# A change to a kernel

A Trainium2 kernel in Tile for eight cores. Each change is traced through the code before it is run; then its result is given, and at the end why.

## The inputs

From the reference program:

~~~python
D_MODEL = 2048
BATCH = 1
SEQ = 512
DEPTH = 1
CHUNK = 64
Q_BLOCK = 128
D_MIX = D_MODEL
FOX_WIDTH = D_MIX // 2
GLA_WIDTH = D_MIX - FOX_WIDTH
FOX_HEAD_DIM = 128
FOX_HEADS = FOX_WIDTH // FOX_HEAD_DIM
GLA_HEADS = 4
GLA_DV = GLA_WIDTH // GLA_HEADS
GLA_DK = GLA_DV // 2
GLA_KEY_WIDTH = GLA_HEADS * GLA_DK
GLA_GATE_RANK = 16
GLA_GATE_TEMP = 16.0
D_FF = 4 * D_MODEL
N_MOD = 6
EPS = 1e-6
IN_SIZES = (FOX_WIDTH, FOX_WIDTH, FOX_WIDTH, FOX_HEADS,
            GLA_KEY_WIDTH, GLA_KEY_WIDTH, GLA_WIDTH, GLA_GATE_RANK, GLA_WIDTH)
IN_OFFSETS = tuple(int(o) for o in np.cumsum(IN_SIZES)[:-1])
D_IN_PROJ = int(sum(IN_SIZES))
kernel_name = "hymba_fox_gla_sandwich_adaln_block"
_drawn_inputs = setup_float32
def setup_float32(seed: int = 0) -> dict:
    key = jax.random.key(0)
    ks = jax.random.split(key, 20)
    nrm = lambda k, shape, s: jax.random.normal(k, shape, jnp.float32) * s
    gain = lambda k, shape: 1.0 + nrm(k, shape, 0.02)
    L = DEPTH
    return {
        "x": nrm(ks[0], (BATCH, SEQ, D_MODEL), 1.0),
        "c": nrm(ks[1], (BATCH, D_MODEL), 1.0),
        "w_ada": nrm(ks[2], (L, D_MODEL, N_MOD * D_MODEL), 0.5 * D_MODEL ** -0.5),
        "b_ada": nrm(ks[3], (L, N_MOD * D_MODEL), 0.02),
        "g_pre_mix": gain(ks[4], (L, D_MODEL)),
        "g_post_mix": gain(ks[5], (L, D_MODEL)),
        "w_in": nrm(ks[6], (L, D_MODEL, D_IN_PROJ), D_MODEL ** -0.5),
        "b_fgate": 2.0 + nrm(ks[7], (L, FOX_HEADS), 0.1),
        "w_gla_a2": nrm(ks[8], (L, GLA_GATE_RANK, GLA_KEY_WIDTH), GLA_GATE_RANK ** -0.5),
        "b_gla_a2": nrm(ks[9], (L, GLA_KEY_WIDTH), 0.02),
        "g_fox_out": gain(ks[10], (L, FOX_HEADS, FOX_HEAD_DIM)),
        "g_gla_out": gain(ks[11], (L, GLA_HEADS, GLA_DV)),
        "w_out": nrm(ks[12], (L, D_MIX, D_MODEL), D_MIX ** -0.5),
        "g_pre_mlp": gain(ks[13], (L, D_MODEL)),
        "g_post_mlp": gain(ks[14], (L, D_MODEL)),
        "w_mlp_in": nrm(ks[15], (L, D_MODEL, D_FF), D_MODEL ** -0.5),
        "w_mlp_out": nrm(ks[16], (L, D_FF, D_MODEL), D_FF ** -0.5),
    }
def setup_float32(seed=0):
    import zlib
    import numpy as np
    out = dict(_drawn_inputs(seed))
    spreads = {}
    factors = {'g_pre_mix': 6.624,
     'g_post_mix': 21.421,
     'b_fgate': 6.149,
     'b_gla_a2': 8.0,
     'g_fox_out': 200.0,
     'g_gla_out': 70.855,
     'g_pre_mlp': 84.828,
     'g_post_mlp': 106.097}
    for name, (base, spread) in spreads.items():
        noise = np.random.default_rng([zlib.crc32(name.encode()), seed]).standard_normal(out[name].shape)
        drawn = base * np.exp(spread * noise) if base else spread * noise
        out[name] = __import__('jax').numpy.asarray(drawn.astype(out[name].dtype))
    for name, factor in factors.items():
        out[name] = (out[name] * factor).astype(out[name].dtype)
    return out
def setup_inputs():
    return {k: jnp.asarray(v).astype(jnp.bfloat16) for k, v in setup_float32(0).items()}
~~~

## The kernel

This version passes the check below. Parts that the changes do not touch are left out, as marked.

~~~python
import numpy as np
import ml_dtypes
import concourse.bass as bass
import concourse.tile as tile
from concourse import mybir
BF = mybir.dt.bfloat16
F16 = mybir.dt.float16
F32 = mybir.dt.float32
AF = mybir.ActivationFunctionType
ALU = mybir.AluOpType
GROUPS = [list(range(8))]
EPS = 1e-6
# ... lines 13 to 20 left out
def _consts():
# ... lines 22 to 27 left out
            bf[16 * r + t, 256 + t] = 1.0
            bf[16 * r + t, 288 + 16 + t] = 1.0
    f = np.zeros((128, 514), np.float32)
    f[:, 0:128] = (q[:, None] <= q[None, :])
    f[:, 128:256] = 1.0
    f[:, 256:384] = (q[:, None] // 64 == q[None, :] // 64) & (q[:, None] > q[None, :])
    f[:, 384] = (q < 64)
    f[:, 385] = (q >= 64)
    f[:, 386:514] = (q[:, None] % 32 == q[None, :] % 32)
    o = np.zeros((36, 132), np.float32)
    for row in range(36):
        j = row % 4
        o[row, j] = 1.0
        o[row, 4 + 32 * j:36 + 32 * j] = 1.0
    pair = np.zeros((8, 8), np.float32)
    for p in range(8):
        for r in range(8):
            pair[p, r] = float(p // 2 == r // 2)
    return bf.astype(ml_dtypes.bfloat16), f, o, pair
def kernel(tc: tile.TileContext, ins: dict, outs: list) -> None:
    nc = tc.nc
    out = outs[0]
# ... lines 50 to 54 left out
    pid = nc.partition_id()
# ... lines 56 to 58 left out
    from contextlib import ExitStack
    es = ExitStack()
    with es:
        pool = es.enter_context(tc.tile_pool(name="main", bufs=1))
        big = es.enter_context(tc.tile_pool(name="big", bufs=1))
        wk = es.enter_context(tc.tile_pool(name="wk", bufs=2))
        sm = es.enter_context(tc.tile_pool(name="sm", bufs=4))
        cm = es.enter_context(tc.tile_pool(name="cm", bufs=2))
# ... lines 67 to 71 left out
        def psum_fill(shape, dt=F32):
            return pfill.tile(shape, dt, name="ps_fill", tag="ps_fill")
        def psum_at(shape, dt=F32):
            return pat.tile(shape, dt, name="ps_at", tag="ps_at")
        chain = []
        streams = iter(range(1, 40))
        def ld(dst, src_, depth=4, after=None):
            ins_ = nc.sync.dma_start(out=dst, in_=src_).ins
            if after is not None:
                tc.add_manual_dep(ins_, after.name, SYNC, reason="leave the queues to the exchange")
            if len(chain) >= depth:
                tc.add_manual_dep(ins_, chain[-depth].name, SYNC, reason="bounded load queue")
            chain.append(ins_)
        def rearr(ap, pat_, **kw):
            return ap.rearrange(pat_, **kw)
        t_cb = pool.tile([128, 320], BF, name="t_cb")
        t_cf = pool.tile([128, 514], F32, name="t_cf")
        t_oh = pool.tile([36, 132], F16, name="t_oh")
        crow = pool.tile([128, 2], BF, name="crow")
        gpre_r = pool.tile([16, 128], BF, name="gpre_r")
        bada = ins["b_ada"][0].rearrange("(m j c) -> j m c", m=6, j=4)
        padaA = cm.tile([36, 2, 512], F16, name="padaA", tag="ag")
        g_id = pid // 2
        a2 = pool.tile([17, 128], BF, name="a2")
        gcol = pool.tile([128, 2], BF, name="gcol")
        fb = pool.tile([128, 1], BF, name="fb")
        pairm = pool.tile([8, 1], F32, name="pairm")
        x_res = pool.tile([128, 2, 512], BF, name="x_res")
        def ap_of(ap, dims, off=0):
            return bass.AP(ap.tensor, ap.offset + off, dims)
        sl = nc.scalar.dma_start
        with nc.allow_non_contiguous_dma(reason="parameter vectors"):
            nc.sync.dma_start(out=crow[:], in_=ins["c"][0:1, :].rearrange("o (k p) -> p (o k)", p=128))
            sl(out=t_oh[:], in_=d_co[:])
            sl(out=gpre_r[:], in_=ins["g_pre_mix"][0].rearrange("(k p) -> k p", p=128))
        nc.gpsimd.dma_start(out=padaA[32:36, :, :], in_=bada[:, 0:2, :])
# ... lines 108 to 119 stand in the diff
        load_ada(1)
        ld(x_t[0][:], xv[:, 0, :], depth=8)
        ld(x_t[1][:], xv[:, 1, :], depth=8)
        ident = t_cb[:, 0:128]
        ident16 = pool.tile([128, 128], F16, name="ident16")
        maskp = t_cb[:, 128:256]
        sel = [t_cb[:, 256:288], t_cb[:, 288:320]]
        triones = t_cf[:, 0:256]
        tri = t_cf[:, 0:128]
        onesf = t_cf[:, 128:256]
# ... lines 130 to 132 left out
        oh = t_oh[:, 0:4]
        eps_t = pool.tile([128, 1], F32, name="eps_t")
        nc.vector.memset(eps_t[:], EPS)
        ones16 = pool.tile([128, 128], F16, name="ones16")
        nc.vector.memset(ones16[:], 1.0)
        cf = pool.tile([128, 2], F32, name="cf")
        ce = pool.tile([128, 2], F32, name="ce")
        cact = pool.tile([128, 2, 32], BF, name="cact")
# ... lines 141 to 144 left out
        with tc.issue_after(exp_c.ins), nc.allow_non_contiguous_dma(reason="parameter vectors"):
# ... lines 146 to 161 left out
        def ada_gather(dst, src_):
            with tc.collective(replica_groups=GROUPS, shared_outs=[dst[0:32]], sems=1, stream=next(streams)) as cc:
                inc = cc.remote_dma_broadcast_einops(
                    dst[0:32], src_[0:128:32], remote_sem=cc.sems[0], repeat="R j m c -> S (R j) m c")
                cc.wait_inc(cc.sems[0], inc, acquire=[dst[0:32]])
# ... lines 167 to 170 left out
        w_in = ins["w_in"][0]
        wTG = big_tile(64, [128, 16, 272], "wTG")
        wTF = big_tile(0, [128, 16, 129], "wTF")
        wF = {n: big_tile(48 + 4 * i, [128, 16, 128], "w" + n) for i, n in enumerate(("gq", "fq", "fk", "gr"))}
        def load_cols(dst, off, width, **kw):
            ld(dst, w_in[:, bass.ds(off, width)].rearrange("(k p) c -> p k c", p=128), **kw)
        ld(t_cf[:], d_cf[:], depth=8)
        load_cols(wTG[:, :, 256:272], 5128, 16, depth=8)
        load_cols(wTG[:, :, 0:128], g_id * 128 + 3592, 128, after=last_mod)
        load_cols(wTG[:, :, 128:256], pid * 128 + 4104, 128)
        load_cols(wF["gq"][:], g_id * 128 + 3080, 128)
        with nc.allow_non_contiguous_dma(reason="forget gate column"):
            load_cols(wTF[:, :, 128:129], pid + 3072, 1)
# ... lines 184 to 198 stand in the diff
            nc.scalar.activation(tmp[:], ssq, AF.Ln, bias=eps_t[:], scale=1.0 / n)
            nc.scalar.activation(dst, tmp[:], AF.Exp, scale=-0.5)
        xn_of = {}
        def x_tile(c):
            ssq = sm.tile([128, 2], F32, name="ssq2")
            xn = wk.tile([128, 2048], F16, name="xn", tag="b4")
            junk = xn[:].bitcast(BF)
            nc.scalar.activation(junk[:, 0:1024], x_t[c][:, 0:1024], AF.Square, accum_out=ssq[:, 0:1])
            nc.vector.tensor_tensor_reduce(junk[:, 1024:2048], x_t[c][:, 1024:2048], x_t[c][:, 1024:2048], 1.0, 0.0,
                                           ALU.mult, ALU.add, ssq[:, 1:2])
            rs = sm.tile([128, 1], F32, name="rs")
            nc.vector.tensor_scalar(rs[:], ssq[:, 1:2], 1.0 / 2048, EPS, ALU.mult, ALU.add)
            nc.scalar.activation(rs[:], ssq[:, 0:1], AF.Ln, bias=rs[:], scale=1.0 / 2048)
            nc.scalar.activation(rs[:], rs[:], AF.Exp, scale=-0.5)
            nc.vector.tensor_scalar(xn[:], x_t[c][:], rs[:], None, ALU.mult)
            xn_of[c] = xn
        pg = psum_at([128, 16], BF)
# ... lines 216 to 223 left out
        done = {}
        active = []
        clock = [0.0]
        def start(name, gen, ready=0.0):
            active.append([name, gen, max(ready, 0.0), ()])
        def run(until=None):
            while active and (until is None or until not in done):
                t = clock[0]
                pick, soonest = None, None
                for u in active:
                    if any(n not in done for n in u[3]):
                        continue
                    r = max([u[2]] + [done[n] for n in u[3]])
                    if r <= t:
                        pick = u
                        break
                    if soonest is None or r < soonest:
                        soonest = r
                if pick is None:
                    assert soonest is not None, [u[0] for u in active]
                    clock[0] = soonest
                    continue
                pick[3] = ()
                try:
                    y = next(pick[1])
                    if y[0] == "at":
                        pick[2] = y[1]
                    elif y[0] == "need":
                        pick[2], pick[3] = 0.0, y[1]
                    else:
                        clock[0] += y[0]
                        pick[2] = clock[0] + y[1]
                except StopIteration:
                    done[pick[0]] = max(pick[2], clock[0])
                    active.remove(pick)
# ... lines 259 to 262 left out
        def scale_shift(pt, g, hf):
            for kk in range(4):
                k = 4 * g + kk
                g1, s1 = gs[:, k // 4, k % 4:k % 4 + 1], sh[:, k // 4, k % 4:k % 4 + 1]
                src_ = pt[:, kk].rearrange("p a b -> p (a b)")
                if k % 2 == 0:
                    nc.vector.tensor_scalar(xnT[hf][:, k, :], src_, g1, s1, ALU.mult, ALU.add)
                else:
                    nc.scalar.activation(xnT[hf][:, k, :], src_, AF.Identity, bias=s1, scale=g1)
        def mod_a():
            pts = [(psum_fill if g < 3 else psum_at)([128, 4, 2, 128], F16) for g in range(4)]
            for g in range(4):
                transposes(pts[g], g, 0, 0)
            pc = psum_at([128, 2, 4, 4])
# ... lines 277 to 279 left out
            nc.vector.scalar_tensor_tensor(gs[:], pc[:, 1].rearrange("p b j -> p j b"), 1.0, gpre_c[:], ALU.add, ALU.mult)
            nc.vector.tensor_copy(sh[:], pc[:, 0].rearrange("p b j -> p j b"))
            for g in range(4):
                transposes(pts[g], g, 0, 1)
            for g in range(4):
                scale_shift(pts[g], g, 0)
# ... lines 286 to 292 stand in the diff
                transposes(pt, g, 1, 1)
                scale_shift(pt, g, 1)
                yield (0.5, 0.2)
            yield (0.0, 0.8)
        fqT = pool.tile([128, 512], F32, name="fqT")
        fkT = pool.tile([128, 512], F32, name="fkT")
        gqT = pool.tile([128, 512], BF, name="gqT")
        fv = pool.tile([128, 4, 128], BF, name="fv")
        ffc = pool.tile([128, 4], F32, name="ffc")
        gkm = pool.tile([128, 2, 4, 128], BF, name="gkm")
        gv = pool.tile([128, 4, 128], BF, name="gv")
        ga_b = pool.tile([128, 4, 16], BF, name="ga_b")
        silT = pool.tile([128, 512], F32, name="silT")
# ... lines 306 to 312 stand in the diff
        def accumulate(ps, lhs, rhs, n):
            for k in range(16):
                nc.tensor.matmul(ps, lhs(k), rhs(k), start=(k == 0), stop=(k == 15))
                if k % 4 == 3 and k < 15:
# ... lines 317 to 319 left out
        def proj_tg(c, at):
            yield ("need", ("mod%d" % (c // 2),))
            yield ("at", at)
            ps = psum_fill([128, 272])
            yield from accumulate(ps[:], lambda k: tok(c, k), lambda k: wTG[:, k, :], 272)
            nc.vector.tensor_copy(ga_b[:, c, :], ps[:, 256:272])
            for i in range(2):
                nc.scalar.mul(gkm[:, i, c, :], ps[:, 0:128], chunk_ind[:, i:i + 1])
            nc.vector.tensor_copy(gv[:, c, :], ps[:, 128:256])
            yield (0.56, 0.4)
        def proj_tf(c, at):
            yield ("need", ("mod%d" % (c // 2),))
            yield ("at", at)
            ps = psum_fill([128, 129])
            yield from accumulate(ps[:], lambda k: tok(c, k), lambda k: wTF[:, k, :], 129)
            nc.vector.tensor_copy(ffc[:, c:c + 1], ps[:, 128:129])
            nc.scalar.copy(fv[:, c, :], ps[:, 0:128])
            yield (0.27, 0.4)
        def proj_f(n, hf, at):
            yield ("need", ("mod%d" % hf,))
            yield ("at", at)
            ps = psum_fill([128, 256])
            yield from accumulate(ps[:], lambda k: wF[n][:, k, :], lambda k: xnT[hf][:, k, :], 256)
            tk = slice(256 * hf, 256 * hf + 256)
            if n == "gq":
                nc.scalar.mul(gqT[:, tk], ps[:], 128.0 ** -0.5)
            elif n == "fq":
                nc.scalar.mul(fqT[:, tk], ps[:], -(128.0 ** -0.5))
            elif n == "fk":
# ... lines 349 to 357 stand in the diff
            a = wk.tile(shape, F32, name=nm)
            nc.scalar.activation(a[:], z, AF.Abs)
            nc.scalar.activation(a[:], a[:], AF.Exp, scale=-1.0)
            nc.scalar.activation(a[:], a[:], AF.Ln, bias=1.0)
            nc.vector.scalar_tensor_tensor(dst, z, 0.0, a[:], ALU.min, ALU.subtract)
        gla_recv = pool.tile([8, 2, 256], F32, name="gla_recv")
        gla_row = pool.tile([1, 2, 256], F32, name="gla_row")
        def gla(hf):
            yield ("need", tuple("tg%d" % (2 * hf + i) for i in range(2)))
            pga = psum_at([16, 256], BF)
# ... lines 368 to 371 left out
            pz = psum_at([128, 256])
            for i in range(2):
                nc.tensor.matmul(pz[:, 128 * i:128 * i + 128], gaT[:, hf, 128 * i:128 * i + 128], a2[:], start=True, stop=True)
            la = wk.tile([128, 256], F32, name="la", bufs=1)
            log_sigmoid(la[:], pz[:], [128, 256], "lsg")
            yield (0.15, 2.1)
            pd = psum_at([128, 260])
# ... lines 379 to 384 left out
            for i in range(2):
                nc.vector.tensor_tensor(kd[:, i, :], dec[:, 0:256],
                                        gkm[:, i, 2 * hf:2 * hf + 2, :].rearrange("p c k -> p (c k)"), ALU.mult)
            yield (0.6, 1.3)
            pu = psum_at([128, 4, 128])
# ... lines 390 to 392 left out
            for n in range(4):
                if hf == 0 and n == 0:
                    nc.vector.tensor_copy(stf[:, 0, :], pu[:, 0, :])
                else:
                    prev = stf[:, n - 1, :]  if n else stf[:, 3, :]
                    nc.vector.scalar_tensor_tensor(stf[:, n, :], prev, dec[:, 256 + n:257 + n], pu[:, n, :],
                                                   ALU.mult, ALU.add)
            st_b = wk.tile([128, 4, 128], BF, name="st_b", bufs=1)
            nc.scalar.copy(st_b[:], stf[:])
            yield (0.3, 2.2)
            yield ("need", ("gq%d" % hf,))
            po = psum_at([128, 256])
            for n in range(4):
                t0 = 256 * hf + 64 * n
# ... lines 407 to 413 stand in the diff
            nc.vector.tensor_copy(gla_row[:, hf, :], pr[:])
            with tc.collective(replica_groups=GROUPS, shared_outs=[gla_recv[:, hf, :]], sems=1, stream=next(streams)) as cc:
# ... lines 416 to 432 stand in the diff
            yield (0.0, 1.8)
            z = sm.tile([128, 2], F32, name="ffz")
            nc.vector.tensor_scalar(z[:], ffc[:, 2 * hf:2 * hf + 2], fb[:], None, ALU.add)
            log_sigmoid(lf[:, 2 * hf:2 * hf + 2], z[:], [128, 2], "lsf")
            lb = []
            for i in range(2):
                t = wk.tile([128, 128], F32, name=f"lfb{i}")
                nc.vector.tensor_scalar(t[:], onesf, lf[:, 2 * hf + i:2 * hf + i + 1], None, ALU.mult)
                lb.append(t)
            ps = psum_at([128, 256])
            nc.tensor.matmul(ps[:], lb[0][:], triones, start=True, stop=(False))
            nc.tensor.matmul(ps[:, 128:256], lb[1][:], tri, start=False, stop=(hf == 0))
            if hf == 0:
                nc.vector.tensor_tensor(lfb_sum[:], lb[0][:], lb[1][:], ALU.add)
            else:
                for i in range(2):
                    nc.tensor.matmul(ps[:, 128 * i:128 * i + 128], lfb_sum[:], onesf, start=False, stop=(i == 1))
            nc.vector.tensor_copy(cumb[:, 256 * hf:256 * hf + 256], ps[:])
            yield (0.8 + 0.5 * hf, 0.5)
        def fox(hf):
            yield ("need", ("cum%d" % hf, "fq%d" % hf, "fk%d" % hf))
            cs = (2 * hf, 2 * hf + 1)
            ps_, pTs = [], []
            for c in cs:
                n = 128 * (c + 1)
                ps = psum_at([128, 512])
                nc.tensor.matmul(ps[:, 0:n], fqT[:, 128 * c:128 * c + 128], fkT[:, 0:n], start=True, stop=False)
                nc.tensor.matmul(ps[:, n - 128:n], ident, maskp, start=False, stop=True)
                lg = wk.tile([128, 512], F32, name="lg", tag="f512", bufs=4)
                mn = sm.tile([128, 1], F32, name="mn")
                nc.vector.tensor_tensor_reduce(lg[:, 0:n], ps[:, 0:n], cumb[:, 0:n], 1.0, 3.0e38, ALU.add, ALU.min, mn[:])
                p = wk.tile([128, 512], F16, name="p")
                nc.scalar.activation(p[:, 0:n], lg[:, 0:n], AF.Exp, bias=mn[:], scale=-1.0)
# ... lines 466 to 468 left out
            for i, c in enumerate(cs):
                ppt = psum_at([128, 4, 128], F16)
                for kb in range(c + 1):
                    nc.tensor.transpose(ppt[:, kb, :], ps_[i][:, 128 * kb:128 * kb + 128], ident16[:])
                pT = wk.tile([128, 4, 128], F16, name="pT")
                nc.vector.tensor_copy(pT[:, 0:c + 1, :], ppt[:, 0:c + 1, :])
# ... lines 475 to 500 stand in the diff
        gg = pool.tile([128, 512], F32, name="gg")
        grow = big_tile(5, [128, 3, 512], "grow")
        x1 = pool.tile([128, 2, 512], F32, name="x1")
        def load_rows():
            for i, nm in enumerate(("g_post_mix", "g_pre_mlp", "g_post_mlp")):
                nc.sync.dma_start(out=grow[:, i, :],
                                  in_=ins[nm][0].rearrange("(j c) -> j c", j=4).unsqueeze(1).to_broadcast([4, 32, 512]))
            xr = ins["x"][0].rearrange("(h i r t) (j c) -> r h j i t c", h=2, i=2, r=8, j=4)
            for hf in range(2):
                for j in range(4):
                    nc.sync.dma_start(out=x_res[32 * j:32 * j + 32, hf, :],
                                      in_=xr[bass.ds(pid, 1), hf, j].rearrange("o i t c -> (o i) t c"))
        def rest_of_ada():
            ada_sR = cm.tile([128, 4, 512], F16, name="ada_sR", tag="ag")
# ... lines 515 to 522 stand in the diff
            yield (0.0, 6.0)
            for m, dst in ((2, gm), (3, sf), (4, gf), (5, gg)):
                ps = psum_at([128, 512])
                for j in range(4):
                    nc.tensor.matmul(ps[32 * j:32 * j + 32, :], t_oh[:, 4 + 32 * j:36 + 32 * j], padaR[:, m - 2, :],
                                     start=True, stop=True)
                if m == 3:
                    nc.vector.tensor_copy(dst[:], ps[:])
                elif m == 4:
                    nc.vector.scalar_tensor_tensor(dst[:], ps[:], 1.0, grow[:, 1, :], ALU.add, ALU.mult)
# ... lines 533 to 548 stand in the diff
                cc.wait_inc(cc.sems[0], inc, acquire=[yr[:]])
            res[c] = yr
        def sum_rows(yrs):
            ps = psum_at([128, 512])
            for i, yr in enumerate(yrs):
                for j in range(4):
                    nc.tensor.matmul(ps[32 * j:32 * j + 32, :], sel[i], yr[:, 512 * j:512 * j + 512], start=(i == 0), stop=(i == 1))
            return ps
        def row_rstd(src_, out_):
            sq = wk.tile([128, 512], F32, name="sq512", tag="f512", bufs=4)
            ssq = sm.tile([128, 1], F32, name="ssq")
            nc.scalar.activation(sq[:], src_, AF.Square, accum_out=ssq[:])
            yield (0.0, 1.0)
            pq = psum_at([128, 1])
            nc.tensor.matmul(pq[:], m4, ssq[:], start=True, stop=True)
            rs = sm.tile([128, 1], F32, name="rs")
            rstd_of(rs[:], pq[:], 2048)
            out_.append(rs)
        y_of = {}
# ... lines 568 to 579 stand in the diff
            yield ("need", ("mix%d" % hf, "ada"))
# ... lines 581 to 598 stand in the diff
            h2s = wk.tile([128, 512], BF, name="h2s")
            nc.scalar.copy(h2s[:], pt[:].rearrange("p a b -> p (a b)"))
            h2T = cm.tile([128, 8, 512], BF, name="h2T", tag="ag")
            with tc.collective(replica_groups=GROUPS, shared_outs=[h2T[:]], sems=1, stream=next(streams)) as cc:
                inc = cc.remote_dma_broadcast_einops(h2T[:], h2s[:], remote_sem=cc.sems[0], repeat="R p c -> S p R c")
                cc.wait_inc(cc.sems[0], inc, acquire=[h2T[:]])
            h2_of[hf] = h2T
            yield (0.3, 6.0)
        w1 = []
# ... lines 608 to 614 stand in the diff
                w1.append(t)
        def load_w2():
            w2v = ins["w_mlp_out"][0].rearrange("(k p) d -> p k d", p=128)
            for h in range(2):
                t = big_tile(32 + 16 * h, [128, 4, 2048], f"w2_{h}")
                for q in range(4):
                    ld(t[:, q, :], w2v[:, 4 * h + q, :], depth=2)
                w2.append(t)
        z_of = {}
        def mlp_in(hf, at, hid):
            yield ("need", ("mid%d" % hf,))
            yield ("at", at)
            h2T = h2_of[hf]
            for f in range(8):
                ps = psum_fill([128, 256])
                for k in range(16):
                    j, b = k // 4, k % 4
                    nc.tensor.matmul(ps[:], w1[k // 8][:, k % 8, 128 * f:128 * f + 128],
                                     h2T[:, :, 128 * b + 32 * j:128 * b + 32 * j + 32], start=(k == 0), stop=(k == 15))
                    if k % 4 == 3 and k < 15:
                        yield (0.53, 0.0)
                rv = ps[:].rearrange("p (R c t) -> p R c t", R=8, c=2)
                ov = hid[:, f, :].rearrange("p (c R t) -> p R c t", R=8, c=2)
                r = wk.tile([128, 256], F32, name="relu")
                nc.scalar.activation(r[:], ps[:], AF.Relu)
                nc.vector.tensor_tensor(ov, r[:].rearrange("p (R c t) -> p R c t", R=8, c=2), rv, ALU.mult)
                yield (0.53, 0.0)
            yield (0.0, 0.9)
        def mlp_out(hf, at, hid):
            yield ("need", ("in%d" % hf,))
            yield ("at", at)
            for c in (0, 1):
                def mm(ps, j, c=c):
                    for f in range(8):
                        nc.tensor.matmul(ps[:], hid[:, f, 128 * c:128 * c + 128], w2[f // 4][:, f % 4, 512 * j:512 * j + 512],
# ... lines 650 to 703 stand in the diff
        start("tg2", proj_tg(2, 0.0))
        start("tg3", proj_tg(3, 0.0))
        start("gq1", proj_f("gq", 1, 0.0))
        start("tf2", proj_tf(2, 0.0))
        start("tf3", proj_tf(3, 0.0))
# ... lines 709 to 721 stand in the diff
        start("out1", mlp_out(1, 0.0, hids[1]))
        run()
~~~

## The check

Each version is built for the chip and then run in the instruction-level simulator with its race detector on. The run must end, and the outputs must be finite and agree with the reference within bounds. A version can fail by a data race, a semaphore race, a deadlock, NaN or inf, wrong values, a read of memory that it has not written, or a refusal by the build. The simulator fills memory that was never written with NaN and refuses most reads of bytes that still belong to an earlier tile. Tile gives a tile its slot at its first write; tiles of one tag take their slots in the order in which the code first writes them, while other ready work may be reordered; a deadlock over slots is found when the kernel is built. The race detector takes semaphore waits and drains, with what follows from them, as order. Queue order serves between TensorE's matmuls and transposes, except in the row-tile case below; on another engine it does not order a compute instruction's write after an earlier compute instruction's read, whatever the distance. It also counts as data races, when nothing orders them, two engines on one PSUM bank and 32-partition quadrant, reads included; two matmuls from different row tiles of one tiling mode into one bank and quadrant; and two Pool instructions in which different Q7 cores both read or both write the same 16 partitions, the cores being counted from each operand's start partition. A wait on an engine's compute instruction covers its earlier compute instructions. Most reads of SBUF or PSUM bytes last written under another tensor's name are refused, padding included.

## Change 1, to the kernel above

~~~diff
--- before.py
+++ after.py
@@ -108,12 +108,12 @@
         wada = ins["w_ada"][0].rearrange("(k p) n -> p k n", p=128)
         xv = ins["x"][0].rearrange("(c p) d -> p c d", p=128)
         ada_w = {}
-        ada_at = {0: 0, 1: 8, 2: 73, 3: 81, 4: 73, 5: 81}
+        ada_at = {0: 0, 1: 8, 2: 73, 3: 81, 4: 16, 5: 24}
         def load_ada(m):
             t = big_tile(ada_at[m], [128, 2, 2048], f"ada{m}")
             for q in range(2):
                 ld(t[:, :, q * 1024:(q + 1) * 1024], wada[:, :, m * 2048 + q * 1024:m * 2048 + (q + 1) * 1024],
-                   depth=8 if m < 2 else 3)
+                   depth=8 if m < 2 else 2)
             ada_w[m] = t
         x_t = [big_tile(16 + 4 * c, [128, 2048], f"x_t{c}") for c in range(4)]
         load_ada(0)
@@ -184,15 +184,12 @@
         load_cols(wTF[:, :, 0:128], pid * 128 + 2048, 128)
         load_cols(wF["fq"][:], pid * 128, 128)
         load_cols(wF["fk"][:], pid * 128 + 1024, 128)
-        ld(x_t[2][:], xv[:, 2, :])
-        ld(x_t[3][:], xv[:, 3, :])
-        load_cols(wF["gr"][:], pid * 128 + 5144, 128)
+        load_cols(wF["gr"][:], pid * 128 + 5144, 128, depth=3)
+        ld(x_t[2][:], xv[:, 2, :], depth=3)
+        ld(x_t[3][:], xv[:, 3, :], depth=3)
         wo = big_tile(8, [128, 2, 2048], "wo")
-        ld(wo[:, 0, :], ins["w_out"][0][bass.ds(pid * 128, 128), :])
-        ld(wo[:, 1, :], ins["w_out"][0][bass.ds(pid * 128 + 1024, 128), :])
-        pairB = pool.tile([8, 128], F32, name="pairB")
-        nc.vector.memset(pairB[:], 1.0)
-        nc.vector.tensor_scalar(pairB[:], pairB[:], pairm[:], None, ALU.mult)
+        ld(wo[:, 0, :], ins["w_out"][0][bass.ds(pid * 128, 128), :], depth=2)
+        ld(wo[:, 1, :], ins["w_out"][0][bass.ds(pid * 128 + 1024, 128), :], depth=2)
         xnT = [big_tile(32 + 8 * h, [128, 16, 256], f"xnT{h}") for h in range(2)]
         def rstd_of(dst, ssq, n):
             tmp = sm.tile([128, 1], F32, name="rs_tmp")
@@ -286,7 +283,10 @@
             clock[0] = 19.0
             yield (0.0, 0.0)
         def mod_b():
-            yield ("at", 41.0)
+            yield ("at", 41.5)
+            x_tile(2)
+            x_tile(3)
+            yield (0.0, 3.0)
             for g in range(4):
                 pt = psum_fill([128, 4, 2, 128], F16)
                 transposes(pt, g, 1, 0)
@@ -306,7 +306,8 @@
         lf = pool.tile([128, 4], F32, name="lf")
         cumb = pool.tile([128, 512], F32, name="cumb")
         catT = pool.tile([128, 2, 512], BF, name="catT")
-        o_gla = pool.tile([128, 2, 256], F32, name="o_gla")
+        rs_g = pool.tile([128, 4], F32, name="rs_g")
+        rs_f = pool.tile([128, 4], F32, name="rs_f")
         gaT = pool.tile([17, 2, 256], BF, name="gaT")
         nc.vector.memset(gaT[:], 1.0)
         stf = pool.tile([128, 4, 128], F32, name="stf")
@@ -349,9 +350,8 @@
                 nc.vector.tensor_copy(fkT[:, tk], ps[:])
             else:
                 e = wk.tile([128, 256], F32, name="sil_e")
-                nc.scalar.activation(e[:], ps[:], AF.Exp, scale=-1.0)
-                nc.vector.tensor_scalar(e[:], e[:], 1.0, None, ALU.add)
-                nc.vector.reciprocal(e[:], e[:])
+                log_sigmoid(e[:], ps[:], [128, 256], "lsg")
+                nc.scalar.activation(e[:], e[:], AF.Exp)
                 nc.vector.tensor_tensor(silT[:, tk], e[:], ps[:], ALU.mult)
             yield (0.53, 0.6)
         def log_sigmoid(dst, z, shape, nm):
@@ -407,7 +407,8 @@
                 nc.tensor.matmul(po[:, 64 * n:64 * n + 64], st_b[:, n, :], gqT[:, t0:t0 + 64], start=True, stop=True)
             sq = wk.tile([128, 256], F32, name="sq")
             nc.scalar.activation(sq[:], po[:], AF.Square)
-            nc.vector.tensor_copy(o_gla[:, hf, :], po[:])
+            og_ = wk.tile([128, 256], F32, name="rs256")
+            nc.vector.tensor_scalar(og_[:], po[:], gcol[:, 1:2], None, ALU.mult)
             yield (0.25, 0.6)
             pr = psum_at([1, 256])
             nc.tensor.matmul(pr[:], onesf[:, 0:1], sq[:], start=True, stop=True)
@@ -416,17 +417,20 @@
                 inc = cc.remote_dma_broadcast_einops(
                     gla_recv[:, hf, :], gla_row[:, hf, :], remote_sem=cc.sems[0], repeat="R o c -> S (R o) c")
                 cc.wait_inc(cc.sems[0], inc, acquire=[gla_recv[:, hf, :]])
-            yield (0.5, 6.0)
+            yield (0.5, 0.0)
             yield ("need", ("gr%d" % hf,))
-            tk = slice(256 * hf, 256 * hf + 256)
-            pq = psum_at([128, 256])
-            nc.tensor.matmul(pq[:], pairB[:], gla_recv[:, hf, :], start=True, stop=True)
-            rs = wk.tile([128, 256], F32, name="rs256")
-            nc.scalar.activation(rs[:], pq[:], AF.Ln, bias=eps_t[:], scale=1.0 / 256.0)
-            nc.scalar.activation(rs[:], rs[:], AF.Exp, scale=-0.5)
-            nc.vector.scalar_tensor_tensor(rs[:], o_gla[:, hf, :], gcol[:, 1:2], rs[:], ALU.mult, ALU.mult)
-            nc.vector.tensor_tensor(catT[:, 1, tk], rs[:], silT[:, tk], ALU.mult)
-            yield (0.6, 2.0)
+            nc.vector.tensor_tensor(catT[:, 1, 256 * hf:256 * hf + 256], og_[:], silT[:, 256 * hf:256 * hf + 256], ALU.mult)
+            yield (0.0, 0.6)
+        def gla_rs(hf):
+            yield ("need", ("gla%d" % hf,))
+            yield (0.0, 6.0)
+            pq = psum_at([128, 2])
+            for i in range(2):
+                nc.tensor.matmul(pq[:, i:i + 1], gla_recv[:, hf, 128 * i:128 * i + 128], pairm[:], start=True, stop=True)
+            tmp = sm.tile([128, 2], F32, name="rs2")
+            nc.scalar.activation(tmp[:], pq[:], AF.Ln, bias=eps_t[:], scale=1.0 / 256.0)
+            nc.scalar.activation(rs_g[:, 2 * hf:2 * hf + 2], tmp[:], AF.Exp, scale=-0.5)
+            yield (0.1, 0.5)
         lfb_sum = pool.tile([128, 128], F32, name="lfb_sum")
         def fox_cum(hf):
             yield ("need", tuple("tf%d" % (2 * hf + i) for i in range(2)))
@@ -475,26 +479,25 @@
                 pTs.append(pT)
                 yield (0.07 * (c + 1), 0.3 if i == 0 else 0.6)
             po = psum_at([128, 2, 128])
-            pl = psum_at([128, 2, 128])
             for i, c in enumerate(cs):
                 for kb in range(c + 1):
                     nc.tensor.matmul(po[:, i, :], fv[:, kb, :], pTs[i][:, kb, :], start=(kb == 0), stop=(kb == c))
+            pov = po[:].rearrange("p a b -> p (a b)")
+            nc.vector.tensor_scalar(catT[:, 0, 256 * hf:256 * hf + 256], pov, gcol[:, 0:1], None, ALU.mult)
+            sq = wk.tile([128, 256], F32, name="sq")
+            nc.scalar.activation(sq[:], pov, AF.Square)
+            yield (0.2 + 0.3 * hf, 0.5)
+            pss = psum_at([128, 4])
             for i, c in enumerate(cs):
+                nc.tensor.matmul(pss[:, i:i + 1], sq[:, 128 * i:128 * i + 128], onesf[:, 0:1], start=True, stop=True)
                 for kb in range(c + 1):
-                    nc.tensor.matmul(pl[:, i, :], ones16[:], pTs[i][:, kb, :], start=(kb == 0), stop=(kb == c))
-            sq = wk.tile([128, 256], F32, name="sq")
-            nc.scalar.activation(sq[:], po[:].rearrange("p a b -> p (a b)"), AF.Square)
-            rs = wk.tile([128, 256], F32, name="rs256")
-            nc.scalar.activation(rs[:], pl[:].rearrange("p a b -> p (a b)"), AF.Square, scale=(128.0 * EPS) ** 0.5)
-            yield (0.4 + 0.5 * hf, 0.6)
-            pss = psum_at([128, 256])
-            nc.tensor.matmul(pss[:], onesf, sq[:], start=True, stop=True)
-            nc.vector.tensor_tensor(rs[:], rs[:], pss[:], ALU.add)
-            nc.scalar.activation(rs[:], rs[:], AF.Ln, scale=1.0 / 128.0)
-            nc.scalar.activation(rs[:], rs[:], AF.Exp, scale=-0.5)
-            nc.vector.scalar_tensor_tensor(catT[:, 0, 256 * hf:256 * hf + 256], po[:].rearrange("p a b -> p (a b)"),
-                                           gcol[:, 0:1], rs[:], ALU.mult, ALU.mult)
-            yield (0.55, 2.2)
+                    nc.tensor.matmul(pss[:, 2 + i:3 + i], pTs[i][:, kb, :], ones16[:, 0:1], start=(kb == 0), stop=(kb == c))
+            l2 = sm.tile([128, 2], F32, name="rs2")
+            nc.scalar.activation(l2[:], pss[:, 2:4], AF.Square, scale=(128.0 * EPS) ** 0.5)
+            nc.vector.tensor_tensor(l2[:], l2[:], pss[:, 0:2], ALU.add)
+            nc.scalar.activation(l2[:], l2[:], AF.Ln, scale=1.0 / 128.0)
+            nc.scalar.activation(rs_f[:, 2 * hf:2 * hf + 2], l2[:], AF.Exp, scale=-0.5)
+            yield (0.3, 0.0)
         gm = pool.tile([128, 512], F32, name="gm")
         gf = pool.tile([128, 512], F32, name="gf")
         sf = pool.tile([128, 512], F32, name="sf")
@@ -515,8 +518,9 @@
             padaR = cm.tile([36, 4, 512], F16, name="padaR", tag="ag")
             nc.gpsimd.dma_start(out=padaR[32:36, :, :], in_=bada[:, 2:6, :])
             for m in range(2, 6):
+                load_ada(m)
+            for m in range(2, 6):
                 yield ("at", ADA_AT[m])
-                load_ada(m)
                 ada_mod(m, ada_sR[:, m - 2, :])
                 yield (0.6, 0.0)
             ada_gather(padaR, ada_sR)
@@ -533,16 +537,7 @@
                 else:
                     nc.vector.tensor_tensor(dst[:], ps[:], grow[:, 0 if m == 2 else 2, :], ALU.mult)
                 yield (0.35, 0.3)
-        def scatter_rows(c, mm, cost, res):
-            y = wk.tile([128, 2048], BF, name="y_part", tag="b4")
-            for j in range(4):
-                ps = psum_fill([128, 512])
-                yield from mm(ps, j)
-                if j % 2 == 0:
-                    nc.vector.tensor_copy(y[:, 512 * j:512 * j + 512], ps[:])
-                else:
-                    nc.scalar.copy(y[:, 512 * j:512 * j + 512], ps[:])
-                yield (cost, 0.0)
+        def scatter(c, y, res):
             yr = cm.tile([128, 2048], BF, name=f"y_recv{c % 2}", bufs=1)
             with tc.collective(replica_groups=GROUPS, shared_outs=[yr[:]], sems=1, stream=next(streams)) as cc:
                 inc = cc.remote_dma_broadcast_einops(yr[:], y[:], remote_sem=cc.sems[0], rearrange="R (S t) c -> S (R t) c")
@@ -568,12 +563,19 @@
         def mix_out(hf):
             yield ("need", ("gla%d" % hf, "fox%d" % hf))
             for c in (2 * hf, 2 * hf + 1):
-                def mm(ps, j, c=c):
-                    for i in range(2):
-                        nc.tensor.matmul(ps[:], catT[:, i, 128 * c:128 * c + 128], wo[:, i, 512 * j:512 * j + 512],
-                                         start=(i == 0), stop=(i == 1))
-                    yield (0.0, 0.0)
-                yield from scatter_rows(c, mm, 0.55, y_of)
+                y = wk.tile([128, 2048], BF, name="y_part", tag="b4")
+                tk = slice(128 * c, 128 * c + 128)
+                for j in range(4):
+                    cj = slice(512 * j, 512 * j + 512)
+                    ps0 = psum_fill([128, 512])
+                    nc.tensor.matmul(ps0[:], catT[:, 0, tk], wo[:, 0, cj], start=True, stop=True)
+                    ps1 = psum_at([128, 512])
+                    nc.tensor.matmul(ps1[:], catT[:, 1, tk], wo[:, 1, cj], start=True, stop=True)
+                    y0 = wk.tile([128, 512], F32, name="y0", tag="f512", bufs=4)
+                    nc.scalar.mul(y0[:], ps0[:], rs_f[:, c:c + 1])
+                    nc.vector.scalar_tensor_tensor(y[:, cj], ps1[:], rs_g[:, c:c + 1], y0[:], ALU.mult, ALU.add)
+                    yield (0.55, 0.15)
+                scatter(c, y, y_of)
             yield (0.0, 6.0)
         h2_of = {}
         def mid(hf):
@@ -581,18 +583,17 @@
             ps = sum_rows([y_of[2 * hf], y_of[2 * hf + 1]])
             yield (0.6, 0.0)
             r = []
+            yg = wk.tile([128, 512], F32, name="h2f", tag="f512", bufs=4)
+            nc.vector.tensor_tensor(yg[:], ps[:], gm[:], ALU.mult)
             yield from row_rstd(ps[:], r)
-            rs = r[0]
-            nc.vector.scalar_tensor_tensor(x1[:, hf, :], ps[:], rs[:], gm[:], ALU.mult, ALU.mult)
-            nc.vector.tensor_tensor(x1[:, hf, :], x1[:, hf, :], x_res[:, hf, :], ALU.add)
-            yield (0.1, 2.4)
-            yield from row_rstd(x1[:, hf, :], r)
-            rs2 = r[1]
+            nc.vector.scalar_tensor_tensor(x1[:, hf, :], yg[:], r[0][:], x_res[:, hf, :], ALU.mult, ALU.add)
+            yield (0.1, 1.8)
             h2f = wk.tile([128, 512], F32, name="h2f", tag="f512", bufs=4)
             h2 = wk.tile([128, 512], BF, name="h2")
-            nc.vector.scalar_tensor_tensor(h2f[:], x1[:, hf, :], rs2[:], gf[:], ALU.mult, ALU.mult)
-            nc.vector.tensor_tensor(h2[:], h2f[:], sf[:], ALU.add)
-            yield (0.1, 2.2)
+            yield from row_rstd(x1[:, hf, :], r)
+            nc.vector.tensor_tensor(h2f[:], x1[:, hf, :], gf[:], ALU.mult)
+            nc.vector.scalar_tensor_tensor(h2[:], h2f[:], r[1][:], sf[:], ALU.mult, ALU.add)
+            yield (0.1, 1.5)
             pt = psum_at([128, 4, 128], BF)
             for cc_ in range(4):
                 nc.tensor.transpose(pt[:, cc_, :], h2[:, 128 * cc_:128 * cc_ + 128], ident)
@@ -608,7 +609,7 @@
         w2 = []
         def load_w1():
             w1v = ins["w_mlp_in"][0].rearrange("(k p) f -> p k f", p=128)
-            for h, kb in ((0, 16), (1, 73)):
+            for h, kb in ((0, 73), (1, 16)):
                 t = big_tile(kb, [128, 8, 1024], f"w1_{h}")
                 for q in range(4):
                     ld(t[:, 2 * q:2 * q + 2, :], w1v[:, 8 * h + 2 * q:8 * h + 2 * q + 2, :], depth=2)
@@ -650,54 +651,66 @@
                                          start=(f == 0), stop=(f == 7))
                         if f in (1, 3, 5):
                             yield (0.53, 0.0)
-                yield from scatter_rows(2 * hf + c, mm, 0.53, z_of)
+                y = wk.tile([128, 2048], BF, name="y_part", tag="b4")
+                for j in range(4):
+                    ps = psum_fill([128, 512])
+                    yield from mm(ps, j)
+                    if j % 2 == 0:
+                        nc.vector.tensor_copy(y[:, 512 * j:512 * j + 512], ps[:])
+                    else:
+                        nc.scalar.copy(y[:, 512 * j:512 * j + 512], ps[:])
+                    yield (0.53, 0.0)
+                scatter(2 * hf + c, y, z_of)
+                done["z%d" % (2 * hf + c)] = clock[0] + 5.5
             yield (0.0, 5.5)
-        def final(hf):
-            yield ("need", ("out%d" % hf,))
-            ps = sum_rows([z_of[2 * hf], z_of[2 * hf + 1]])
-            yield (0.6, 0.0)
+        def final(c):
+            hf, ci = c // 2, c % 2
+            yield ("need", ("z%d" % c,))
+            ps = psum_at([128, 512])
+            for j in range(4):
+                nc.tensor.matmul(ps[32 * j:32 * j + 32, :], sel[ci], z_of[c][:, 512 * j:512 * j + 512], start=True, stop=True)
+            yg = wk.tile([128, 512], F32, name="h2f", tag="f512", bufs=4)
+            nc.vector.tensor_tensor(yg[:], ps[:], gg[:], ALU.mult)
+            yield (0.3, 0.0)
             r = []
             yield from row_rstd(ps[:], r)
-            rs = r[0]
-            o32 = wk.tile([128, 512], F32, name="h2f", tag="f512", bufs=4)
             ob = wk.tile([128, 512], BF, name="h2")
-            nc.vector.scalar_tensor_tensor(o32[:], ps[:], rs[:], gg[:], ALU.mult, ALU.mult)
-            nc.vector.tensor_tensor(ob[:], o32[:], x1[:, hf, :], ALU.add)
+            nc.vector.scalar_tensor_tensor(ob[:], yg[:], r[0][:], x1[:, hf, :], ALU.mult, ALU.add)
             og = cm.tile([128, 8, 512], BF, name="og", tag="ag")
+            lo = 16 * ci
+            src_ = ob[:].rearrange("(j u t) c -> j u t c", j=4, u=2)[:, ci]
             with tc.collective(replica_groups=GROUPS, shared_outs=[og[:]], sems=1, stream=next(streams)) as cc:
-                inc = cc.remote_dma_broadcast_einops(og[:], ob[:], remote_sem=cc.sems[0], repeat="R p c -> S p R c")
+                inc = cc.remote_dma_broadcast_einops(og[:].rearrange("(j u t) r c -> j u t r c", j=4, u=2)[:, ci], src_,
+                                                     remote_sem=cc.sems[0], repeat="R j t c -> S j t R c")
                 cc.wait_inc(cc.sems[0], inc, acquire=[og[:]])
             ov = out[0].rearrange("(c r t) d -> c t r d", c=4, r=8)
             for j in range(4):
-                for ci in range(2):
-                    eng = nc.sync if ci == 0 else nc.scalar
-                    eng.dma_start(out=ov[2 * hf + ci, :, :, 512 * j:512 * j + 512],
-                                  in_=og[32 * j + 16 * ci:32 * j + 16 * ci + 16, :, :])
+                eng = nc.sync if j % 2 == 0 else nc.scalar
+                eng.dma_start(out=ov[c, :, :, 512 * j:512 * j + 512], in_=og[32 * j + lo:32 * j + lo + 16, :, :])
             yield (0.1, 0.0)
-        ADA_AT = {2: 48.0, 3: 51.5, 4: 55.0, 5: 58.5}
+        ADA_AT = {2: 48.5, 3: 51.5, 4: 55.0, 5: 58.5}
         start("mod0", mod_a())
         run()
         done["mod0"] = 20.0
         start("mix0", mix_out(0))
+        start("grs0", gla_rs(0))
         start("fox0", fox(0))
         start("gla0", gla(0))
         start("cum0", fox_cum(0))
-        start("tg0", proj_tg(0, 22.0))
-        start("tg1", proj_tg(1, 22.0))
-        start("gq0", proj_f("gq", 0, 25.0))
+        start("tg0", proj_tg(0, 21.5))
+        start("tg1", proj_tg(1, 21.5))
+        start("gq0", proj_f("gq", 0, 24.5))
         start("tf0", proj_tf(0, 28.8))
         start("tf1", proj_tf(1, 28.8))
         start("fq0", proj_f("fq", 0, 31.7))
         start("fk0", proj_f("fk", 0, 34.6))
+        start("gr0", proj_f("gr", 0, 37.5))
         run("fk0")
-        load_rows()
-        x_tile(2)
-        x_tile(3)
-        start("mod1", mod_b())
-        start("gr0", proj_f("gr", 0, 40.6))
         start("ada", rest_of_ada())
         start("mid0", mid(0))
+        start("mod1", mod_b())
         start("mix1", mix_out(1))
+        start("grs1", gla_rs(1))
         start("fox1", fox(1))
         start("gla1", gla(1))
         start("cum1", fox_cum(1))
@@ -709,13 +722,15 @@
         start("fq1", proj_f("fq", 1, 0.0))
         start("fk1", proj_f("fk", 1, 0.0))
         start("gr1", proj_f("gr", 1, 0.0))
+        run("tg2")
+        load_rows()
         run("gr1")
         load_w1()
         load_w2()
         hids = [wk.tile([128, 8, 256], BF, name=f"hid{h}", tag="b4h") for h in range(2)]
         start("mid1", mid(1))
-        start("final0", final(0))
-        start("final1", final(1))
+        for c in range(4):
+            start("final%d" % c, final(c))
         start("in0", mlp_in(0, 72.0, hids[0]))
         start("out0", mlp_out(0, 0.0, hids[0]))
         start("in1", mlp_in(1, 0.0, hids[1]))
~~~

### Trace

1. Hunks in order.
   - `ada_at`: ada4 and ada5 move to 16 and 24; load depth 3 becomes 2.
   - Loads: gr goes ahead of `x_t[2]`, `x_t[3]`; `pairB` is dropped.
   - `mod_b`: takes in `x_tile(2)`, `x_tile(3)` at 41.5.
   - `o_gla` goes; `rs_g`, `rs_f` [128,4] arrive.
   - silu goes through `log_sigmoid`.
   - `gla`: `og_` (tag rs256) holds scaled po; the row statistic moves to a new generator `gla_rs`.
   - `fox`: statistics become token columns in `pss` [128,4].
   - `rest_of_ada`: all four loads are issued first.
   - `scatter_rows` becomes `scatter`; `mix_out` combines ps0 and ps1 with `rs_f`, `rs_g`.
   - `mid`: multiplies reordered. w1 halves swap to 73 and 16.
   - `final` runs per c, sending 4x16 partitions. Start list and ready times are edited.

2. fox algebra. For o/l the rstd divided by l is 1/sqrt(mean(o²) + eps·l²). `Square(scale=(128·EPS)**0.5)` of l plus ss, then `Ln(scale=1/128)`, then `Exp(-0.5)`, gives exactly that. Could a `start=True` in one column spoil another column's sum, since it clears the bits of the whole bank? The order is col 0 (one matmul), col 2 (kb 0..c), col 1, col 3. Every group is finished before the next start, and the Trainium skill says that data is not cleared. This closes.

3. gla_rs shapes. `gla_recv[:, hf, 128i:128i+128]` is K=8, M=128; `pairm` is [8,1]; the result is one token column. It is scaled by 1/256, then Ln and Exp. The layout matches `rs_g[:, c:c+1]` applied to output rows that are tokens. The arithmetic closes.

4. Who writes `rs_g` before its first read? The only writer is in `gla_rs`: `nc.scalar.activation(rs_g[:, 2 * hf:2 * hf + 2], tmp[:], AF.Exp, scale=-0.5)`. The reader is in `mix_out`: `scalar_tensor_tensor(y[:, cj], ps1[:], rs_g[:, c:c + 1], ...)`. The gate of `mix_out` is the unchanged line `yield ("need", ("gla%d" % hf, "fox%d" % hf))`. It does not name `grs%d`. So the Python emission order is decided only by the clock.

5. Running the clock for hf=0. `gla_rs` needs gla0, then does `yield (0.0, 6.0)`, which sets its ready time to clock + 6. Only on the next pick does it emit the matmul and the write of `rs_g`. So the write is emitted at gla0 + 6 at the earliest. `mix_out(0)` is emitted at max(gla0, fox0), and it stands first in `active`.

6. Numbers. gr0 becomes eligible at 37.5; four steps of about 0.53 and 0.6 latency give about 40.3, a little more with fox steps ahead of it. gla0 then emits `catT[:, 1, ...]`, yields (0.0, 0.6), and is done near 41 to 42. grs0 would write near 47 to 48.

7. fox0 needs fk0 (eligible at 34.6, done about 37.3 or somewhat later) and cum0. Its printed yields are 0.37, 0.74, 0.7 and 0.3, plus those in the left-out lines after the logits. It would be done near 42 to 43. To hide the gap it would have to end about 10 µs after fk0; the printed costs come to about 2. So mix0 is picked around 42 to 43, and its j=0 trip reads `rs_g[:, 0:1]` before any instruction writing `rs_g` exists.

8. Does dependency tracking repair it? Tile builds read-after-write edges from accesses already traced. At this read there is no earlier write of `rs_g`; the later write of `gla_rs` becomes a write after the read. Nothing else, such as a memset, initialises `rs_g`: its only other mention is the `pool.tile` line. The read takes bytes never written.

9. hf=1 for comparison. gla1 needs gr1, the last projection in the list; fox1 needs fk1 just ahead of it. Both end within a few µs, and grs1 again lags by 6. The same ordering results for `rs_g[:, 2:4]`.

10. `rs_f` by contrast: its write precedes fox's last yield, and `mix_out` needs fox. This closes.

11. x_t against ada. `rest_of_ada` now emits `load_ada(2..5)` on its first pick, before any yield. "ada" is listed ahead of "mod1", which yields `("at", 41.5)` first. So ada5 at 24..31, over `x_t[2]` (24) and `x_t[3]` (28), is emitted before `x_tile(2)` reads them. Whether this overwrites or waits depends on `big_tile`, whose lines are left out. It is a second suspicion of the same class, not decided here.

12. `final`. `sel[ci]` fills rows 32j+16ci+t; the other rows are zero, and Ln(EPS) stays finite. The output DMAs read `og[32j+lo : +16]`, exactly the received rows. og1 may have to wait until h2T1 or og0 frees a slot of `ag`; in1 needs nothing from og1, so no cycle shows. The source splits partitions as (j, t); how the broadcast helper lowers this is not visible. z slots: final0 comes 5.5 after z0, while out1's first scatter is over 8 µs of matmuls later. This closes.

13. `mid` and `f512`. yg, sq512 and h2f use four slots; yg and h2f are each read soon after they are written, and sq512 is never read. `og_` has two buffers and two uses. No fault here.

14. Weighing. The missing `grs` in the need of `mix_out` puts the first read of `rs_g` ahead of its only writer on the traced clock, and no printed line reverses it. The early ada5 load points to the same class. The forecast is a read of never-written memory, met at `mix_out(0)`; NaN further on would be only its consequence.

Verdict before the run: it reads memory that it has not written, or goes out of bounds (chance of passing: 6 in 100).

### Result

The version was refused by the build.

~~~text
AssertionError: an SBUF operand that walks partition rows in a dim other than its first is built with AP.rearrange_multi_partition, not passed as a plain AP: AP(tensor=Tile(name='og_1578', shape=VecI64([128, 8, 512]), dtype=dt.bfloat16, base_partition=0, manual_sbuf_range=None, manual_base_name=None, donated_from=None), offset=0, ap=[[131072, 4], [4096, 16], [512, 8], [1, 512]], const_val=None, runtime_checks=(), dep_tracking_offset=None)
~~~

## Trying a fix

The message refuses the destination view `og` in `final`. A row of `og` holds 8*512 = 4096 elements, so `[131072, 4]` steps 32 rows and `[4096, 16]` steps one: the added split `(j u t)` walks partitions in two dims. The source view of `ob` splits alike. The repair must walk partitions in dim 0 alone. The 128-row call of the kernel before the change does so; its extra rows are finite and unread, and `final` stays one per `c`.

Separately, steps 4 to 8 hold: `mix_out` reads `rs_g`, which only `gla_rs` writes, six clock units after `gla%d`. Its need lacks `grs%d` for both halves, so the read is traced before any write. Naming `grs%d` there supplies the order; a memset would give wrong values.

~~~diff
--- before.py
+++ after.py
@@ -562,5 +562,5 @@
         y_of = {}
         def mix_out(hf):
-            yield ("need", ("gla%d" % hf, "fox%d" % hf))
+            yield ("need", ("gla%d" % hf, "grs%d" % hf, "fox%d" % hf))
             for c in (2 * hf, 2 * hf + 1):
                 y = wk.tile([128, 2048], BF, name="y_part", tag="b4")
@@ -679,8 +679,6 @@
             og = cm.tile([128, 8, 512], BF, name="og", tag="ag")
             lo = 16 * ci
-            src_ = ob[:].rearrange("(j u t) c -> j u t c", j=4, u=2)[:, ci]
             with tc.collective(replica_groups=GROUPS, shared_outs=[og[:]], sems=1, stream=next(streams)) as cc:
-                inc = cc.remote_dma_broadcast_einops(og[:].rearrange("(j u t) r c -> j u t r c", j=4, u=2)[:, ci], src_,
-                                                     remote_sem=cc.sems[0], repeat="R j t c -> S j t R c")
+                inc = cc.remote_dma_broadcast_einops(og[:], ob[:], remote_sem=cc.sems[0], repeat="R p c -> S p R c")
                 cc.wait_inc(cc.sems[0], inc, acquire=[og[:]])
             ov = out[0].rearrange("(c r t) d -> c t r d", c=4, r=8)
~~~

Both operands of the send now have the partition as their first dim, in a form that the earlier kernel built. The unread rows get a zero sum, a finite factor and `x1`, so no NaN enters. `gla_rs` needs only `gla%d`, so the new need closes no cycle. Risks left: the later place of `mix_out` moves slots of `b4`, `f512` and PSUM, the `ag` tag now serves four `og` tiles, and the early ada loads over `x_t` have not yet been run. Chance of passing: 74 in 100.

The patched version passed the check.

The run confirms that the whole `og[:]` and `ob[:]` cure the refusal; it was not run on a chip. Each `final` now sends 128 rows and uses 64, giving up the narrowed send. "The repair must walk partitions in dim 0 alone" is too strong: the message also allows `AP.rearrange_multi_partition`. The `grs%d` need was not tested alone, and "so the read is traced before any write" rests partly on left-out yields of `fox`.

## Why change 1 failed

An SBUF operand passed as a plain AP may step whole partition rows only in its first dim. The assertion gives the rule for the operand of this send; the Trainium skill's SBUF page says that an engine's operand takes its partitions from dim 0 alone, and its DMA page says the same of the SBUF side of a DMA, except for a destination walked through a shape register. Before the change `final` passed whole tiles, `og[:]` and `ob[:]`, whose rows are a single first dim.

On a chip. The build refuses this version, so no program exists and nothing reaches a chip.

The trace in hindsight. Step 12 went wrong. It noted "The source splits partitions as (j, t); how the broadcast helper lowers this is not visible" and moved on without writing out either access pattern. The rearrange and the shape [128, 8, 512] are printed, and they give a whole row as the step of a non-leading dim. That was reason to doubt the operand; that the build refuses it as a plain AP is known only from the message.

The `rs_g` finding of steps 4 to 9 is a separate matter. The build stopped first, so it was not run. On the printed clock it is likely: `mix_out` waited for "gla%d", while the only write comes 6 later in `gla_rs`. The patched version adds "grs%d" to that need, and no run shows whether it would have passed without it.

Step 11's order, ada5 loaded before `x_tile(2)`, stays in the patched version, which passed. If `big_tile` places by offset, as its calls suggest, Tile makes the later tile's first write wait for the last use of the earlier tile on its bytes, even a use that the code writes later. The early load is then a wait, not an overwrite. Step 14 was therefore wrong to say that the early ada5 load "points to the same class" as a read of memory never written.

To carry over. When a change passes a rearranged or sliced view of an SBUF tile as an operand, write the operand's [step, count] list and check that only its first dim steps whole rows, or that the view is built with `AP.rearrange_multi_partition`, as the message asks; a split such as "(j u t) ... -> j u t ..." with one u picked leaves two partition dims.
